# A change to a kernel

A Trainium2 kernel in raw Bass. Each change is traced through the code before it is run; then its result is given, and at the end why.

## The inputs

From the reference program:

~~~python
D_MODEL = 1024
BATCH = 1
SEQ = 512
DEPTH = 1
D_RNN = 1280
N_RNN_BLOCKS = 10
RNN_BLOCK = D_RNN // N_RNN_BLOCKS
RNN_CONV_WIDTH = 4
LRU_C = 8.0
N_HEADS = 8
HEAD_DIM = 128
D_ATTN = N_HEADS * HEAD_DIM
Q_BLOCK = 128
D_FF = 3 * D_MODEL
FFN_CONV_WIDTH = 3
RMS_EPS = 1e-6
SPLIT_SIZES = (D_RNN, D_RNN, D_ATTN, D_ATTN, D_ATTN, N_HEADS, 2 * D_MODEL)
D_IN = sum(SPLIT_SIZES)
N_MOD = 6
kernel_name = "hybrid_rglru_fox_convffn_adaln"
_drawn_inputs = setup_inputs
def setup_inputs(seed: int = 0) -> dict:
    key = jax.random.key(seed)
    ks = iter(jax.random.split(key, 40))
    nrm = lambda shape, s: jax.random.normal(next(ks), shape, jnp.float32) * s
    L = DEPTH
    a0 = jax.random.uniform(next(ks), (L, D_RNN), jnp.float32, 0.9, 0.999)
    return {
        "x": nrm((BATCH, SEQ, D_MODEL), 1.0),
        "c": nrm((BATCH, D_MODEL), 1.0),
        "w_ada": nrm((L, D_MODEL, N_MOD * D_MODEL), D_MODEL ** -0.5),
        "b_ada": nrm((L, N_MOD * D_MODEL), 0.01),
        "g_norm1": 1.0 + nrm((L, D_MODEL), 0.02),
        "w_in": nrm((L, D_MODEL, D_IN), D_MODEL ** -0.5),
        "w_rnn_conv": nrm((L, RNN_CONV_WIDTH, D_RNN), RNN_CONV_WIDTH ** -0.5),
        "b_rnn_conv": nrm((L, D_RNN), 0.01),
        "w_lru_a": nrm((L, N_RNN_BLOCKS, RNN_BLOCK, RNN_BLOCK), RNN_BLOCK ** -0.5),
        "b_lru_a": nrm((L, D_RNN), 0.01),
        "w_lru_i": nrm((L, N_RNN_BLOCKS, RNN_BLOCK, RNN_BLOCK), RNN_BLOCK ** -0.5),
        "b_lru_i": nrm((L, D_RNN), 0.01),
        "lru_lambda": jnp.log(a0) - jnp.log1p(-a0),
        "b_fgate": 3.0 + nrm((L, N_HEADS), 0.1),
        "w_proj_rnn": nrm((L, D_RNN, D_MODEL), D_RNN ** -0.5),
        "w_proj_attn": nrm((L, D_ATTN, D_MODEL), D_ATTN ** -0.5),
        "w_out": nrm((L, D_MODEL, D_MODEL), D_MODEL ** -0.5),
        "g_norm2": 1.0 + nrm((L, D_MODEL), 0.02),
        "w_ffn_up": nrm((L, D_MODEL, 2 * D_FF), D_MODEL ** -0.5),
        "w_ffn_conv": nrm((L, FFN_CONV_WIDTH, D_FF), FFN_CONV_WIDTH ** -0.5),
        "b_ffn_conv": nrm((L, D_FF), 0.01),
        "w_ffn_down": nrm((L, D_FF, D_MODEL), D_FF ** -0.5),
        "w_ada_final": nrm((D_MODEL, 2 * D_MODEL), D_MODEL ** -0.5),
        "b_ada_final": nrm((2 * D_MODEL,), 0.01),
        "g_final": 1.0 + nrm((D_MODEL,), 0.02),
    }
def setup_inputs(seed=0):
    import zlib
    import numpy as np
    out = dict(_drawn_inputs(seed))
    spreads = {}
    factors = {'b_ada': 3.691,
     'g_norm1': 5.088,
     'b_rnn_conv': 8.0,
     'b_lru_a': 35.389,
     'b_lru_i': 31.582,
     'b_fgate': 64.0,
     'g_norm2': 4.952,
     'b_ffn_conv': 37.322,
     'b_ada_final': 5.46,
     'g_final': 9.714}
    for name, (base, spread) in spreads.items():
        noise = np.random.default_rng([zlib.crc32(name.encode()), seed]).standard_normal(out[name].shape)
        drawn = base * np.exp(spread * noise) if base else spread * noise
        out[name] = __import__('jax').numpy.asarray(drawn.astype(out[name].dtype))
    for name, factor in factors.items():
        out[name] = (out[name] * factor).astype(out[name].dtype)
    return out
~~~

## The kernel

This version passes the check below. Parts that the changes do not touch are left out, as marked.

~~~python
import concourse.bass as bass
from concourse import mybir
from contextlib import ExitStack
FP32 = mybir.dt.float32
F32R = mybir.dt.float32r
BF16 = mybir.dt.bfloat16
ACT = mybir.ActivationFunctionType
ALU = mybir.AluOpType
AX_X = mybir.AxisListType.X
ds = bass.ds
P = 128
T = 512
NB = T // P
D = 1024
KD = D // P
DR = 1280
NR = DR // P
H = 8
DFF = 3 * D
NF = DFF // P
EPS = 1e-6
LRU_C = 8.0
MASKED = -1e30
RING = 2
# ... lines 25 to 28 left out
COL_FL = COL_Q + 3 * D
COL_MR = COL_FL + H
COL_MA = COL_MR + D
C_RNN = 0
C_MIX = C_RNN + NR
# ... lines 34 to 40 stand in the diff
V_BADA = 0
V_G1 = V_BADA + 5 * KD
V_CW = V_G1 + KD
V_ROWS_A = V_CW + 4 * NR
V_CB = V_ROWS_A
V_BA, V_BI, V_LAM = V_CB + NR, V_CB + 2 * NR, V_CB + 3 * NR
V_G2 = V_LAM + NR
V_ROWS_B = V_G2 + KD
V_FW = V_ROWS_B
V_FB = V_FW + 3 * NF
V_END = V_FB + NF
M_SH1, M_SC1, M_GT1, M_SH2, M_SC2 = (KD * v for v in range(5))
N_COLS, N_START = 10, 4
def hybrid_block(nc, x, c, w_ada, b_ada, g_norm1, w_in, w_rnn_conv, b_rnn_conv, w_lru_a, b_lru_a,
# ... lines 55 to 58 left out
    with ctx:
        def sem(name):
            return ctx.enter_context(nc.semaphore(name))
# ... lines 62 to 64 left out
        def at(name, kb, shape, dtype=FP32):
            return nc.alloc_sbuf_tensor_at(name, shape, dtype, offset=base + int(kb * KB))
        HI, LO = 0, 1
        h = at("h", 0, [P, 2, KD, T], F32R)
        wsplit = at("wsplit", 32, [P, RING, 2, 2048], F32R)
        wraw = at("wraw", 64, [P, RING, 2048])
# ... lines 71 to 77 stand in the diff
        yatt = at("yatt", 112, [P, 2, H, T], F32R)
        x1_nat = at("x1_nat", 128, [P, NB, D])
# ... lines 80 to 94 left out
        ada_diag = at("ada_diag", 178, [P, T])
# ... lines 96 to 100 left out
        ada2_diag = at("ada2_diag", 106, [P, T])
        ada2_diag_last = at("ada2_diag_last", 124, [P, T])
        ada2_split = at("ada2_split", 108, [P, 2, T], F32R)
        ada2_raw = [at("ada2_raw0", 120, [P, 4, T]), at("ada2_raw1", 136, [P, 4, T])]
        pt = at("pt", 160, [P, 2, 1280], F32R)
        vh = at("vh", 170, [P, 2, NB, 2 * P], F32R)
# ... lines 107 to 116 stand in the diff
        wraw_x = at("wraw_x", 80, [P, 2, 2048])
        wsplit_x = at("wsplit_x", 0, [P, 2, 2, 2048], F32R)
        act_x = at("act_x", 144, [P, 4, 2, T], F32R)
        bc = at("bc", 178, [P, 3, D])
        g_rows = at("g_rows", 190, [P, D])
# ... lines 122 to 128 left out
        ident = at("ident", 200, [P, P])
        ones = at("ones", 200.5, [P, P])
        identb = at("identb", 201, [P, P], BF16)
        maskb = at("maskb", 201.25, [P, P], BF16)
        vec = at("vec", 201.5, [P, V_END])
        mod = at("mod", 203, [P, 5 * KD])
# ... lines 135 to 139 left out
        def cols(a, n):
            return small[:, a:a + n]
        cact, csig, ccol = cols(0, KD), cols(8, KD), cols(152, KD)
# ... lines 143 to 160 stand in the diff
        w_adf_v = w_ada_final.rearrange("(k p) n -> p k n", p=P)
        w_pr_v = w_proj_rnn[0].rearrange("(k p) n -> p k n", p=P)
        w_pa_v = w_proj_attn[0].rearrange("(k p) n -> p k n", p=P)
        w_out_v = w_out[0].rearrange("(k p) n -> p k n", p=P)
# ... lines 165 to 168 left out
        x_v = x[0].rearrange("(b p) d -> p b d", p=P)
# ... lines 170 to 174 left out
        w_loaded = [sem(f"w_loaded{s}") for s in range(RING)]
        c_loaded = sem("c_loaded")
# ... lines 177 to 184 stand in the diff
        out_stored = sem("out_stored")
        w_hi = sem("w_hi")
        w_lo = sem("w_lo")
        w_used = sem("w_used")
        tile0 = sem("tile0")
# ... lines 190 to 205 left out
        xT_copied = sem("xT_copied")
        gs_done = sem("gs_done")
# ... lines 208 to 212 left out
        ada_mm = sem("ada_mm")
        ada_pick = sem("ada_pick")
        ada_sum = sem("ada_sum")
        ada_out = sem("ada_out")
# ... lines 217 to 257 left out
        mb_mul = sem("mb_mul")
        mb_add = sem("mb_add")
# ... lines 260 to 276 stand in the diff
        fconv0 = sem("fconv0")
        fconv_tap = sem("fconv_tap")
        fgelu = sem("fgelu")
        act_done = sem("act_done")
# ... lines 281 to 297 left out
        def landed(c0, i=0, stride=2):
            return 16 * (c0 // 2 + 1) + 8 * stride * i
# ... lines 300 to 306 stand in the diff
        S_AT = [(2, 0), (4, 0), (2, P), (3, 0)]
        S_ORDER = (0, 2, 3, 1)
# ... lines 309 to 311 left out
        PT_AT = {0: (5, 0, 0), 1: (6, 0, 4 * P), 3: (6, 3 * P, 7 * P), 2: (4, 2 * P, 8 * P)}
        SCALE = float(P) ** -0.5
# ... lines 314 to 317 left out
        def _(sp):
            def load(c0, i, src, k, n, stride=2):
                s = c0 % 2
                sp.wait_ge(w_lo, c0 + 1 + stride * i)
                sp.dma_start(wraw[:, s, 0:k * n].rearrange("p (k n) -> p k n", k=k), src)\
                  .then_inc(w_loaded[s], 16)
            def load_ada(idx, src, raw=(ada_raw[:, 0], ada_raw[:, 1])):
# ... lines 325 to 332 stand in the diff
                if n >= 6:
                    sp.wait_ge(ada_mm, 1)
                sp.dma_start(ada_first[:, n % 6],
                             cols_of(w_ada_v, T * (n // 2), T)[:, 4 * (n % 2):4 * (n % 2) + 4, :])\
# ... lines 337 to 341 left out
            for b in range(NB):
                sp.dma_start(x_nat[:, b], x_v[:, b]).then_inc(x_loaded[b], 16)
# ... lines 344 to 366 left out
            def load_nF(i4):
                row = nF_dram.rearrange("(a h) t -> a (h t)", a=1)[:, ds(i4 * (T // 2), 2 * T)]
                sp.dma_start(nFb[:, :, :].rearrange("p h t -> p (h t)"), row.broadcast_to([P, 2 * T]))\
                  .then_inc(nF_loaded, 16)
            load(C_ATT, 0, cols_of(w_in_v, COL_Q, 256), KD, 256)
            load(C_ATT + 1, 0, cols_of(w_in_v, COL_K, 256), KD, 256)
            load(C_ATT + 2, 0, cols_of(w_in_v, COL_V, 256), KD, 256)
            sp.wait_ge(fl_step, 6)
# ... lines 375 to 380 stand in the diff
                load_ada2(i4 // 2 + 3)
                load(C_ATT, i4, cols_of(w_in_v, COL_Q + 64 * i4, 256), KD, 256, 1)
                load(C_ATT + 1, i4, cols_of(w_in_v, COL_K + 64 * i4, 256), KD, 256, 1)
                load(C_ATT + 2, i4, cols_of(w_in_v, COL_V + 64 * i4, 256), KD, 256, 1)
                sp.wait_ge(s_add, 2 * i4)
                load_nF(i4)
            for i in range(1, H // 2):
                load_step(4 * i)
                if i < H // 2 - 1:
                    load_ada2(2 * i + 4)
# ... lines 391 to 401 stand in the diff
            load_up(0)
            for idx in range(10, 12):
                load_up(idx - 9)
                load_ada(idx, cols_of(w_ada_v, T * idx, T))
            with sp.Fori(3, 7) as i:
# ... lines 407 to 415 left out
            sp.wait_ge(act_lo, 8)
# ... lines 417 to 421 left out
            for b in range(NB):
                for half in range(2):
                    sp.wait_ge(o_done, 2 * b + half + 1)
                    cs = slice(T * half, T * half + T)
# ... lines 426 to 443 left out
        def _(ae):
            def hi(c0, i=0, n=2048, stride=2):
                s = c0 % 2
                ae.wait_ge(w_loaded[s], landed(c0, i, stride))
                ae.wait_ge(w_used, c0 + 1 + stride * i)
                ae.activation(wsplit[:, s, HI, 0:n], wraw[:, s, 0:n], ACT.Copy).then_inc(w_hi, 1)
# ... lines 450 to 467 left out
            for b in range(NB):
                ae.wait_ge(x_loaded[b], 16)
                ae.activation(sq1[:, b], x_nat[:, b], ACT.Square, accum_out=ss1[:, b:b + 1])\
                  .then_inc(ms1_sum, 1)
# ... lines 472 to 479 stand in the diff
            ae.activation(fws[:, HI].rearrange("p k h -> p (k h)"),
                          fw[:, :, :].rearrange("p k h -> p (k h)"), ACT.Copy).then_inc(fw_hi, 1)
            hi(C_RNN)
            for k in range(KD):
                ae.wait_ge(h_tmp, k + 1)
                ae.activation(h[:, HI, k], htmp[:, k % 2], ACT.Identity,
                              bias=mod[:, M_SH1 + k:M_SH1 + k + 1]).then_inc(h_hi, 1)
# ... lines 487 to 490 left out
            def conv_first(i, t):
# ... lines 492 to 497 left out
                ae.activation(xc[:, t], ps[:, t, :], ACT.Identity,
                              scale=vec[:, ds(V_CW + 3 * NR + t + 2 * i, 1)],
                              bias=vec[:, ds(V_CB + t + 2 * i, 1)]).then_inc(conv0, 1)
# ... lines 501 to 506 left out
            def gates_first(i):
                ae.wait_ge(gate_mm, 4 * i + 4)
                wait_from(ae, scan_done, 2 * i)
                for t in range(2):
                    ae.activation(ig[:, t], ps[:, 6 + t, :], ACT.Sigmoid,
                                  bias=vec[:, ds(V_BI + t + 2 * i, 1)]).then_inc(sig_done, 1)
                for t in range(2):
                    ae.activation(rg[:, t], ps[:, 4 + t, :], ACT.Sigmoid,
                                  bias=vec[:, ds(V_BA + t + 2 * i, 1)]).then_inc(sig_done, 1)
# ... lines 516 to 644 left out
            probs_hi(last, 0)
            hi(C_PRA + 1)
# ... lines 647 to 682 stand in the diff
                             (g_rows[:, :], g_final.rearrange("(a n) -> a n", a=1))):
                ae.dma_start(dst, src.broadcast_to([P, src.shape[1]])).then_inc(bc_loaded, 16)
            def down_hi(c0, i=0):
                s = c0 % 2
                ae.wait_ge(w_gated, c0 - C_DOWN + 1 + 2 * i)
                ae.wait_ge(w_used, c0 + 1 + 2 * i)
                ae.activation(wsplit[:, s, HI], wraw[:, s], ACT.Copy).then_inc(w_hi, 1)
                for u in range(2):
                    n = 2 * (c0 - C_DOWN) + u
                    ae.wait_ge(act_done, n + 1 + 4 * i)
                    ae.activation(act_s[:, 2 * (c0 % 2) + u, HI], act[:, n + 4 * i], ACT.Copy)\
                      .then_inc(act_hi, 1)
            def up_step(i, following, weights=True):
                if weights:
                    hi(C_UP + 1, i)
                for t in range(2):
                    if t == 0:
                        ae.wait_ge(tile0, first(C_UP, i))
                    else:
                        ae.wait_ge(w_used, whole(C_UP, i))
                    wait_from(ae, fgelu, 2 * i + t - 1)
                    ae.activation(cv[:, t], ps[:, t, :], ACT.Identity,
                                  scale=vec[:, ds(V_FW + 2 * NF + t + 2 * i, 1)],
                                  bias=vec[:, ds(V_FB + t + 2 * i, 1)]).then_inc(fconv0, 1)
                following(i)
                for t in range(2):
                    wait_from(ae, act_done, 2 * i + t - 1)
                    ae.wait_ge(fconv_tap, 4 * i + 2 * t + 2)
                    ae.activation(gg[:, t], cv[:, t], ACT.Gelu_apprx_tanh).then_inc(fgelu, 1)
# ... lines 712 to 736 left out
        def _(ve):
            F = FP32
            def lo(c0, i=0, n=2048, stride=2):
                s = c0 % 2
                ve.wait_ge(w_hi, c0 + 1 + stride * i)
                ve.tensor_tensor(wsplit[:, s, LO, 0:n], wraw[:, s, 0:n],
                                 wsplit[:, s, HI, 0:n].bitcast(F), ALU.subtract).then_inc(w_lo, 1)
# ... lines 744 to 766 left out
            def ada_halves(idx, acc, split):
                ve.wait_ge(ada_mm, idx)
                ve.wait_ge(ada_part, 8 * (idx - N_START) + ADA_FIRST + 8)
                ve.tensor_copy(split[:, HI], acc[:, :]).then_inc(ada_hl, 1)
# ... lines 771 to 776 left out
            def ada2(idx, k0, k1):
                ada_some(idx, k0, k1, ada2_raw, ada2_acc)
            def ada2_halves(idx):
                ada_halves(idx, ada2_acc, ada2_split)
# ... lines 781 to 798 stand in the diff
                ve.tensor_tensor(row, ps[:, 6, :], row, ALU.add).then_inc(ada_out, 1)
            newton_n = 0
            def newton(r, m):
                nonlocal newton_n
                t = newton_t[:, 0:r.shape[1]]
                for step in (lambda: ve.scalar_tensor_tensor(t, r, -0.5, r, ALU.mult, ALU.mult),
                             lambda: ve.tensor_tensor(t, t, m, ALU.mult),
                             lambda: ve.scalar_tensor_tensor(r, t, 1.5, r, ALU.add, ALU.mult)):
                    step().then_inc(newton_step, 1)
                    newton_n += 1
                    ve.wait_ge(newton_step, newton_n)
            ve.sem_inc(w_lo, RING)
# ... lines 811 to 947 left out
            for d in (13, 11, 9, 7, 5, 3, 1):
                lam_do(ve.tensor_tensor(lam_p, lam_p, lam_u, ALU.mult))
                lam_do(ve.tensor_scalar(lam_p, lam_p, 2.0 / d, None, ALU.add))
            lam_do(ve.tensor_tensor(lam_p, lam_p, lam_t, ALU.mult))
            lam_do(ve.tensor_scalar(lam_u, lam, -1.0, 0.0, ALU.mult, ALU.max))
            lam_do(ve.tensor_tensor(lam_p, lam_p, lam_u, ALU.add))
# ... lines 954 to 960 stand in the diff
            i = NR // 2 - 1
            lo(C_MIX + 1, 0, KD * P)
# ... lines 963 to 970 left out
            def gate_product(j, c0, i=0):
                ve.wait_ge(sigr_done, j + 1)
                ve.wait_ge(w_used, whole(c0, i))
# ... lines 974 to 1013 left out
            def scores_add(i, t):
                if t == 0:
                    ve.wait_ge(nF_loaded, 16 * i)
                for turn, qb in enumerate(S_ORDER):
                    n = P * (qb + 1)
                    bank, a = S_AT[qb]
# ... lines 1020 to 1032 left out
            def probs_lo(i, t):
                for g, (bank, a, n, to) in enumerate(PT_EVAC):
                    ve.wait_ge(pt_hi, 6 * (i - 1) + 3 * t + g + 1)
                    ve.tensor_tensor(pt[:, LO, to:to + n], ps[:, bank, a:a + n],
                                     pt[:, HI, to:to + n].bitcast(F), ALU.subtract).then_inc(pt_lo, 1)
            def y_lo(i, t):
                ve.wait_ge(ya_hi, 2 * (i - 1) + t + 1)
                ve.tensor_tensor(yatt[:, LO, 2 * (i - 1) + t], ps[:, 7, :],
                                 yatt[:, HI, 2 * (i - 1) + t].bitcast(F), ALU.subtract).then_inc(ya_lo, 1)
            def att_step(i, sums=True):
                a, b = 2 * i + 4, 2 * i + 5
                scores_add(i, 0)
                lo(C_ATT, i, stride=4)
# ... lines 1046 to 1052 stand in the diff
                y_lo(i, 0)
                probs_lo(i, 1)
                if sums:
# ... lines 1056 to 1062 left out
                if sums:
                    ada2(a, 7, 8)
                    ada2_halves(a)
                    ada2(b, 0, 3)
# ... lines 1067 to 1073 stand in the diff
                    ada2_halves(b)
                v_lo(i, 1)
            lo(C_ATT + 1)
# ... lines 1077 to 1082 left out
            ada2(4, 7, 8)
            ada2_halves(4)
# ... lines 1085 to 1091 stand in the diff
            v_lo(0, 1)
            with ve.Fori(1, H // 2 - 1) as i:
                att_step(i)
            att_step(H // 2 - 1, sums=False)
# ... lines 1096 to 1101 left out
            probs_lo(last, 0)
            lo(C_PRA + 1)
# ... lines 1104 to 1112 stand in the diff
                    if t == 0:
                        ve.wait_ge(tile0, first(C_PRA + cc))
                    else:
                        ve.wait_ge(w_used, whole(C_PRA + cc))
                    ve.wait_ge(siga_done, jt + 1)
                    ve.tensor_tensor(mt[:, t], ps[:, 2 * (cc % 2) + t, :], sig_a[:, jt], ALU.mult)\
                      .then_inc(mb_mul, 1)
                    ve.wait_ge(mb_mul, jt + 1)
                    ve.tensor_tensor(mt[:, t], mt[:, t], merged_a[:, jt], ALU.add).then_inc(mb_add, 1)
                for t in range(2):
                    jt = 2 * cc + t
# ... lines 1124 to 1174 stand in the diff
                w = wraw[:, s].rearrange("p (u n) -> p u n", u=2)
                ve.tensor_tensor(w, w, bc[:, 0:1].broadcast_to([P, 2, D]), ALU.mult).then_inc(w_gated, 1)
            def gate_down_x(n):
                ve.wait_ge(wx_loaded[n], 16)
                w = wraw_x[:, n].rearrange("p (u n) -> p u n", u=2)
                ve.tensor_tensor(w, w, bc[:, 0:1].broadcast_to([P, 2, D]), ALU.mult).then_inc(wx_gated, 1)
            def down_lo_x(n):
# ... lines 1182 to 1184 left out
                for u in range(2):
                    ve.wait_ge(actx_hi, 2 * n + u + 1)
                    ve.tensor_tensor(act_x[:, 2 * n + u, LO], act[:, NF - 4 + 2 * n + u],
                                     act_x[:, 2 * n + u, HI].bitcast(F), ALU.subtract).then_inc(actx_lo, 1)
# ... lines 1189 to 1196 left out
            def up_step(i, following, idx=None, weights=True):
                if weights:
                    lo(C_UP + 1, i)
                for t in range(2):
                    if t == 1 and idx is not None:
                        ada(idx)
                    ve.wait_ge(fconv0, 2 * i + t + 1)
                    for d in range(1, 3):
                        if d > 1:
                            ve.wait_ge(fconv_tap, 4 * i + 2 * t + d - 1)
                        ve.scalar_tensor_tensor(cv[:, t, d:T], ps[:, t, 0:T - d],
                                                vec[:, ds(V_FW + (2 - d) * NF + t + 2 * i, 1)],
                                                cv[:, t, d:T], ALU.mult, ALU.add).then_inc(fconv_tap, 1)
                following(i)
                for t in range(2):
                    ve.wait_ge(fgelu, 2 * i + t + 1)
                    if t == 0:
                        ve.wait_ge(tile0, first(C_UP + 1, i))
                    else:
                        ve.wait_ge(w_used, whole(C_UP + 1, i))
                    ve.tensor_tensor(act[:, 2 * i + t], gg[:, t], ps[:, 2 + t, :], ALU.mult)\
                      .then_inc(act_done, 1)
                if idx is not None:
                    ada_store_row(idx)
            up_step(0, lambda i: lo(C_UP + 2, i))
            ve.wait_ge(bc_loaded, 48)
            with ve.Fori(1, 7) as i:
                up_step(i, lambda i: lo(C_UP + 2, i), 9 + i)
            ve.wait_ge(ada_out, 16)
            ve.scalar_tensor_tensor(bc[:, 2], bc[:, 2], 1.0, g_rows[:, :], ALU.add, ALU.mult).then_inc(bc_done, 1)
            with ve.Fori(7, NF // 2 - 1) as i:
                up_step(i, lambda i: lo(C_UP + 2, i))
# ... lines 1229 to 1244 left out
            for b in range(NB):
                for half in range(2):
                    n, cs = 2 * b + half, slice(T * half, T * half + T)
# ... lines 1248 to 1267 left out
        def _(te):
            def mm3(dst, lhs, rhs, start, stop):
                te.matmul(dst, lhs(LO), rhs(HI), start=start, stop=False)
                te.matmul(dst, lhs(HI), rhs(LO), start=False, stop=False)
                return te.matmul(dst, lhs(HI), rhs(HI), start=False, stop=stop)
            def w_tile(s, k, t, n):
                return lambda part: wsplit[:, s, part, k * n + P * t:k * n + P * t + P]
            def features(x_, k):
                return lambda part: x_[:, part, k]
            def project(c0, x_, bank, t, n=256, kk=KD, ready=None):
                for k in range(kk):
                    if ready:
                        ready(k)
                    ins = mm3(ps[:, bank, :], w_tile(c0 % 2, k, t, n), features(x_, k), k == 0, k == kk - 1)
                return ins
            def project2(c0, x_, bank, ready):
                for k in range(KD):
                    ready(k)
                    for t in range(2):
                        ins = mm3(ps[:, bank + t, :], w_tile(c0 % 2, k, t, 256), features(x_, k),
                                  k == 0, k == KD - 1)
                        if k == KD - 1:
                            ins.then_inc(tile0 if t == 0 else w_used, 1)
# ... lines 1291 to 1303 left out
            def keep_clock(n, bank=0):
                for _ in range(n):
                    te.matmul(ps[:, bank, 0:P], ones[:, :], ident[:, :], start=True, stop=True)
# ... lines 1307 to 1492 left out
            def pra_first(k0, k1, t):
                for k in range(k0, k1):
                    te.wait_ge(ya_lo, k + 1)
                    ins = mm3(ps[:, t, :], w_tile(C_PRA % 2, k, t, 256), features(yatt, k), k == 0, k == KD - 1)
# ... lines 1497 to 1508 left out
            for t in range(2):
                pra_first(H - 1, H, t).then_inc(tile0 if t == 0 else w_used, 1)
            for cc in range(1, 4):
                te.wait_ge(w_lo, whole(C_PRA + cc))
                for t in range(2):
                    jt = 2 * cc + t
                    if cc == 1:
                        te.wait_ge(s_add, 4 * H)
# ... lines 1517 to 1569 stand in the diff
            with te.Fori(7, NF // 2) as i:
                up_step(i)
            def down_half(s, u, b, half, start, stop):
                return mm3(ps[:, 2 * b + half, :], lambda part: act_s[:, 2 * s + u, part, P * b:P * b + P],
                           lambda part: wsplit[:, s, part, D * u + T * half:D * u + T * half + T], start, stop)
            def down_chunk(c0, i=0, start=False):
                te.wait_ge(w_lo, whole(c0, i))
                te.wait_ge(act_lo, 2 * (c0 - C_DOWN) + 2 + 4 * i)
                for u in range(2):
                    for b in (2, 3, 0, 1):
                        if start and u == 0 and b == 2:
                            te.wait_ge(ada_out, 16)
                        if start and u == 0 and b == 0:
                            te.wait_ge(act_done, NF)
                        for half in range(2):
                            ins = down_half(c0 % 2, u, b, half, start and u == 0, False)
# ... lines 1586 to 1597 left out
            for b in range(NB):
                for half in range(2):
                    for u in range(2):
                        down_half((C_END - 1) % 2, u, b, half, False, False)
                    for n in range(2):
# ... lines 1603 to 1605 left out
                        for u in range(2):
                            ins = down_half_x(n, u, b, half, n == 1 and u == 1)
# ... lines 1608 to 1625 left out
~~~

## The check

Each version is built for the chip and then run in the instruction-level simulator with its race detector on. The run must end, and the outputs must be finite and agree with the reference within bounds. A version can fail by a data race, a semaphore race, a deadlock, NaN or inf, wrong values, a read of memory that it has not written, or a refusal by the build. The simulator fills memory that was never written with NaN and refuses most reads of bytes that still belong to an earlier tile.

## Change 1, to the kernel above

~~~diff
--- before.py
+++ after.py
@@ -34,7 +34,7 @@
 C_ATT = C_MIX + 2 * KD
 C_PRA = C_ATT + 4 * H // 2
 C_OUT = C_PRA + KD // 2
-C_UP = C_OUT + KD // 2
+C_UP = C_OUT + 2
 C_DOWN = C_UP + NF
 C_END = C_DOWN + NF // 2 - 2
 N_DOWN = C_END - C_DOWN
@@ -71,7 +71,8 @@
         yrnn = at("yrnn", 80, [P, 2, NR, T], F32R)
         qk = at("qk", 80, [P, 2, 2, 2, T], F32R)
         sig_a = at("sig_a", 96, [P, KD, T])
-        x1T = at("x1T", 80, [P, KD, T])
+        wsplit_o = at("wsplit_o", 80, [P, 2, 2, 2048], F32R)
+        wraw_o = at("wraw_o", 160, [P, 2, 2048])
         act = at("act", 80, [P, NF, T])
         x_nat = at("x_nat", 112, [P, NB, D])
         xT_out = at("xT_out", 80, [P, KD, T])
@@ -107,10 +108,9 @@
         prob = at("prob", 178, [P, 2, 1280])
         nFb = at("nFb", 188, [P, 2, T])
         mt = at("mt", 180, [P, 2, T])
-        sq2 = at("sq2", 178, [P, 2, T])
-        sqacc = at("sqacc", 182, [P, T])
-        diag = at("diag", 184, [P, T])
+        xn = at("xn", 178, [P, 2, D])
         htmp2 = at("htmp2", 186, [P, 2, T])
+        g1row = at("g1row", 194, [P, D])
         cv = at("cv", 144, [P, 2, T])
         gg = at("gg", 148, [P, 2, T])
         act_s = at("act_s", 160, [P, 4, 2, T], F32R)
@@ -143,18 +143,18 @@
         gs1 = cols(16, KD)
         gs2 = cols(24, KD)
         ss1, rs1 = cols(32, NB), cols(36, NB)
-        ss2, rs2 = cols(40, NB), cols(44, NB)
+        ms2, rs2 = cols(40, NB), cols(44, NB)
         ms3, rs3 = cols(48, NB), cols(52, NB)
         lam_a, lam_e, lam_t, lam_u, lam_p = (cols(56 + NR * j, NR) for j in range(5))
         sp_m8, sp_p4 = cols(106, NR), cols(116, NR)
         ss3 = cols(136, 2 * NB)
+        ss2 = cols(144, 2 * NB)
         newton_t = cols(126, NB)
         nmx = at("nmx", 205.125, [P, 2, NB])
         psum_row = at("psum_row", 205.25, [P, 2, NB])
         rsum = at("rsum", 205.375, [P, 2, NB])
         ones_r = at("ones_r", 205.5, [P, P], F32R)
         ps = ctx.enter_context(nc.psum_tensor("ps", [P, 8, T], FP32))
-        xT_dram = nc.dram_tensor("xT_dram", [P, KD, T], FP32).ap()
         nF_dram = nc.dram_tensor("nF_dram", [H, T], FP32).ap()
         w_in_v = w_in[0].rearrange("(k p) n -> p k n", p=P)
         w_ada_v = w_ada[0].rearrange("(k p) n -> p k n", p=P)
@@ -177,8 +177,9 @@
         ada_first_loaded = [sem(f"ada_first_loaded{n}") for n in range(2 * N_START)]
         ada_loaded = [sem(f"ada_loaded{s}") for s in range(2)]
         lru_loaded = sem("lru_loaded")
-        xT_stored = sem("xT_stored")
-        xT_loaded = sem("xT_loaded")
+        xr_loaded = sem("xr_loaded")
+        g1_loaded = sem("g1_loaded")
+        wo_loaded = [sem(f"wo_loaded{n}") for n in range(2)]
         nF_stored = sem("nF_stored")
         nF_loaded = sem("nF_loaded")
         bc_loaded = sem("bc_loaded")
@@ -260,17 +261,18 @@
         mb_hi = sem("mb_hi")
         mb_lo = sem("mb_lo")
         bc_done = sem("bc_done")
+        o_gated = sem("o_gated")
+        ox_gated = sem("ox_gated")
+        ox_hi = sem("ox_hi")
+        ox_lo = sem("ox_lo")
+        out_mm = sem("out_mm")
         x1_done = sem("x1_done")
-        sq_done = sem("sq_done")
-        sq_added = sem("sq_added")
-        x1n_mm = sem("x1n_mm")
-        x1n_done = sem("x1n_done")
-        ms2_mm = sem("ms2_mm")
+        ms2_sum = sem("ms2_sum")
         ms2_mean = sem("ms2_mean")
         ms2_sqrt = sem("ms2_sqrt")
         rs2_done = sem("rs2_done")
-        diag_done = sem("diag_done")
-        rs2_mm = sem("rs2_mm")
+        xn_done = sem("xn_done")
+        xn_mm = sem("xn_mm")
         h2_tmp = sem("h2_tmp")
         h2_hi = sem("h2_hi")
         h2_lo = sem("h2_lo")
@@ -300,7 +302,7 @@
         def whole(c0, i=0, stride=2):
             return c0 + RING + 1 + stride * i
         def first(c0, i=0, stride=2):
-            return c0 + 1 - (2 * KD if c0 >= C_ATT - 4 else 0) + stride * i
+            return c0 + 1 - (2 * KD if c0 >= C_ATT - 4 else 0) - (2 if c0 >= C_UP else 0) + stride * i
         def wait_from(eng, s, value):
             if not isinstance(value, int) or value > 0:
                 eng.wait_ge(s, value)
@@ -325,8 +327,9 @@
                 for s in range(2):
                     sp.wait_ge(ada_part, 8 * (idx - N_START) + ADA_FIRST + 4 * s - 4)
                     sp.dma_start(raw[s], src[:, 4 * s:4 * s + 4, :]).then_inc(ada_loaded[s], 16)
-            def load_ada2(idx):
-                load_ada(idx, cols_of(w_ada_v, T * idx, T), (ada2_raw[0][:, :, :], ada2_raw[1][:, :, :]))
+            def load_ada2(n):
+                col = 4 if n == 4 else 5 if n == N_COLS - 1 else n + 1
+                load_ada(n, cols_of(w_ada_v, T * col, T), (ada2_raw[0][:, :, :], ada2_raw[1][:, :, :]))
             def cols_of(v, col, n):
                 return v[:, :, ds(col, n)]
             def load_first(n):
@@ -375,6 +378,7 @@
             sp.dma_start(nF_dram, nF[:, :]).then_inc(nF_stored, 16)
             sp.wait_ge(nF_stored, 16)
             load_nF(0)
+            sp.dma_start(g1row[:, :], b_ada[:, 2 * D:3 * D].broadcast_to([P, D])).then_inc(g1_loaded, 16)
             load_ada2(4)
             def load_step(i4):
                 load(C_ATT - 1, i4, cols_of(w_in_v, COL_MA - 256 + 64 * i4, 256), KD, 256, 1)
@@ -391,11 +395,14 @@
             load(C_PRA - 1, 0, cols_of(w_in_v, COL_MA + 768, 256), KD, 256)
             for cc in range(4):
                 load(C_PRA + cc, 0, cols_of(w_pa_v, 256 * cc, 256), KD, 256)
+            for half in range(2):
+                load(C_OUT + half, 0, w_out_v[:, 0:4, T * half:T * half + T], 4, T)
             sp.wait_ge(pv_mm, H)
-            sp.wait_ge(xT_stored, 16)
-            sp.dma_start(x1T[:, :, :], xT_dram).then_inc(xT_loaded, 16)
-            for cc in range(4):
-                load(C_OUT + cc, 0, cols_of(w_out_v, 256 * cc, 256), KD, 256)
+            for half in range(2):
+                sp.dma_start(wraw_o[:, half].rearrange("p (k n) -> p k n", k=4),
+                             w_out_v[:, 4:8, T * half:T * half + T]).then_inc(wo_loaded[half], 16)
+            sp.wait_ge(w_used, whole(C_PRA + 3))
+            sp.dma_start(x1_nat[:, :, :], x_v).then_inc(xr_loaded, 16)
             def load_up(i):
                 load(C_UP, i, cols_of(w_up_v, 256 * i, 256), KD, 256)
                 load(C_UP + 1, i, cols_of(w_up_v, DFF + 256 * i, 256), KD, 256)
@@ -472,8 +479,6 @@
             for k in range(KD):
                 ae.wait_ge(xT_mm, k + 1)
                 ae.activation(xT_out[:, k], ps[:, 2 + k % 4, :], ACT.Copy).then_inc(xT_copied, 1)
-            ae.wait_ge(xT_copied, KD)
-            ae.dma_start(xT_dram, xT_out[:, :, :]).then_inc(xT_stored, 16)
             ae.wait_ge(ms1_mean, 1)
             ae.activation(rs1, ss1, ACT.Sqrt).then_inc(ms1_sqrt, 1)
             ae.wait_ge(small_loaded, 32)
@@ -647,36 +652,51 @@
             y_hi(last, 0)
             probs_hi(last, 1)
             y_hi(last, 1)
+            def out_hi(half):
+                ae.wait_ge(o_gated, half + 1)
+                hi(C_OUT + half)
             for cc in range(4):
-                if cc:
+                if cc == 3:
+                    out_hi(0)
+                elif cc:
                     hi(C_PRA + 1 + cc)
                 for t in range(2):
                     jt = 2 * cc + t
                     ae.wait_ge(mb_add, jt + 1)
                     ae.activation(h[:, HI, jt], mt[:, t], ACT.Copy).then_inc(mb_hi, 1)
-            def x1_rows(half):
-                for b in range(NB):
-                    ae.wait_ge(x1n_mm, 4 * half + b + 1)
-                    ae.activation(x1_nat[:, b, T * half:T * half + T], ps[:, 4 + b, :], ACT.Copy)\
-                      .then_inc(x1n_done, 1)
-            for cc in range(4):
-                hi(C_OUT + 1 + cc)
-                for t in range(2):
-                    jt = 2 * cc + t
-                    wait_from(ae, sq_added, jt - 1)
-                    ae.wait_ge(x1_done, jt + 1)
-                    ae.activation(sq2[:, t], x1T[:, jt], ACT.Square).then_inc(sq_done, 1)
-                if cc == 2:
-                    x1_rows(0)
-            ae.wait_ge(ms2_mean, 1)
-            ae.activation(rs2, ss2, ACT.Sqrt).then_inc(ms2_sqrt, 1)
+            out_hi(1)
+            for half in range(2):
+                ae.wait_ge(ox_gated, half + 1)
+                ae.activation(wsplit_o[:, half, HI], wraw_o[:, half], ACT.Copy).then_inc(ox_hi, 1)
+            hi(C_UP)
             hi(C_UP + 1)
-            for k in range(KD):
-                ae.wait_ge(h2_tmp, k + 1)
-                ae.activation(h[:, HI, k], htmp2[:, k % 2], ACT.Identity,
-                              bias=mod[:, M_SH2 + k:M_SH2 + k + 1]).then_inc(h2_hi, 1)
-            x1_rows(1)
-            ae.wait_ge(h2_lo, KD)
+            def x1_squares(b):
+                for half in range(2):
+                    n = 2 * b + half
+                    ae.wait_ge(x1_done, n + 1)
+                    ae.activation(ps[:, n, :], x1_nat[:, b, T * half:T * half + T], ACT.Square,
+                                  accum_out=ss2[:, n:n + 1]).then_inc(ms2_sum, 1)
+                ae.wait_ge(ms2_mean, 2 * b + 2)
+                ae.activation(rs2[:, b:b + 1], ms2[:, b:b + 1], ACT.Sqrt).then_inc(ms2_sqrt, 1)
+            def h2_high(b):
+                for half in range(2):
+                    n = 2 * b + half
+                    ae.wait_ge(xn_mm, n + 1)
+                    wait_from(ae, h2_lo, n - 1)
+                    for j in range(4):
+                        k = 4 * half + j
+                        ae.activation(htmp2[:, half, P * j:P * j + P], ps[:, n, P * j:P * j + P], ACT.Identity,
+                                      scale=gs2[:, k:k + 1], bias=mod[:, M_SH2 + k:M_SH2 + k + 1])\
+                          .then_inc(h2_tmp, 1)
+                    ae.wait_ge(h2_tmp, 4 * n + 4)
+                    ae.activation(h[:, HI, 4 * half:4 * half + 4, P * b:P * b + P],
+                                  htmp2[:, half].rearrange("p (k t) -> p k t", k=4), ACT.Copy).then_inc(h2_hi, 1)
+            x1_squares(0)
+            for b in range(1, NB):
+                x1_squares(b)
+                h2_high(b - 1)
+            h2_high(NB - 1)
+            ae.wait_ge(h2_lo, 2 * NB)
             for dst, src in ((bc[:, 0], b_ada[:, 5 * D:6 * D]),
                              (bc[:, 1:3].rearrange("p v d -> p (v d)"),
                               b_ada_final.rearrange("(a n) -> a n", a=1)),
@@ -781,18 +801,23 @@
             def ada_first_sums(acc, quarters, before):
                 ada_sums(acc, [(4 * (q % 2) + k, (ada_first_loaded[q], 16) if k == 0 else None, ada_first[:, q % 6, k])
                                for q in quarters for k in range(4)], before)
-            def ada_store(idx, bank=6, picked=ada_diag):
-                ve.wait_ge(ada_mm, idx + 1)
+            def ada_store(n, bank=6, picked=ada_diag, col=None):
+                col = n if col is None else col
+                ve.wait_ge(ada_mm, n + 1)
                 ve.tensor_tensor(picked[:, :].rearrange("p (j n) -> p j n", j=4),
                                  ps[:, bank, :].rearrange("p (j n) -> p j n", j=4),
                                  ident[:, :].rearrange("p (a n) -> p a n", a=1).broadcast_to([P, 4, P]),
                                  ALU.mult).then_inc(ada_pick, 1)
-                ve.wait_ge(ada_pick, idx + 1)
-                m = mod[:, ds(4 * idx, 4)]
+                ve.wait_ge(ada_pick, n + 1 if col is n else n)
+                m = mod[:, ds(4 * col, 4)]
                 ve.tensor_reduce(m, picked[:, :].rearrange("p (j n) -> p j n", j=4), AX_X, ALU.add)\
                   .then_inc(ada_sum, 1)
-                ve.wait_ge(ada_sum, idx + 1)
-                ve.tensor_tensor(m, m, vec[:, ds(V_BADA + 4 * idx, 4)], ALU.add).then_inc(ada_out, 1)
+                ve.wait_ge(ada_sum, n + 1 if col is n else n)
+                ve.tensor_tensor(m, m, vec[:, ds(V_BADA + 4 * col, 4)], ALU.add).then_inc(ada_out, 1)
+            def gate1_store(n, half):
+                ve.wait_ge(ada_mm, n + 1)
+                row = g1row[:, T * half:T * half + T]
+                ve.tensor_tensor(row, ps[:, 7, :], row, ALU.add).then_inc(ada_out, 1)
             def ada_store_row(idx):
                 ve.wait_ge(ada_mm, idx + 1)
                 row = bc[:, :, :].rearrange("p v d -> p (v d)")[:, ds(T * idx - T * N_COLS, T)]
@@ -954,7 +979,6 @@
             lam_do(ve.tensor_scalar(sp_m8, lam_p, -LRU_C, None, ALU.mult))
             lam_do(ve.tensor_scalar(sp_p4, lam_p, LRU_C / 2, None, ALU.mult))
             assert n == LAM_STEPS
-            ve.wait_ge(xT_stored, 16)
             ve.wait_ge(h_tmp, KD)
             with ve.Fori(1, NR // 2) as i:
                 rnn_step(i)
@@ -1046,7 +1070,10 @@
                 probs_norm(i, 0)
                 scores_add(i, 1)
                 probs_norm(i, 1)
-                ada_store(a - 1, 7, ada2_diag if sums else ada2_diag_last)
+                if sums:
+                    ada_store(a - 1, 7, ada2_diag, a)
+                else:
+                    gate1_store(a - 1, 1)
                 probs_lo(i, 0)
                 lo(C_ATT + 1, i, stride=4)
                 qk_lo(i, 0, 0)
@@ -1067,7 +1094,7 @@
                 qk_lo(i, 1, 1)
                 lo(C_ATT + 3, i, stride=4)
                 if sums:
-                    ada_store(a, 7, ada2_diag)
+                    ada_store(a, 7, ada2_diag, a + 1)
                 v_lo(i, 0)
                 if sums:
                     ada2(b, 3, 8)
@@ -1085,7 +1112,8 @@
             ada2(5, 0, 3)
             qk_lo(0, 1, 1)
             lo(C_ATT + 3)
-            ada_store(4, 7, ada2_diag)
+            ve.wait_ge(g1_loaded, 16)
+            gate1_store(4, 0)
             v_lo(0, 0)
             ada2(5, 3, 8)
             ada2_halves(5)
@@ -1104,9 +1132,28 @@
             y_lo(last, 0)
             probs_lo(last, 1)
             y_lo(last, 1)
+            def gate_out(half):
+                ve.wait_ge(w_loaded[half], landed(C_OUT + half))
+                w = wraw[:, half].rearrange("p (k n) -> p k n", k=4)
+                row = g1row[:, T * half:T * half + T].rearrange("p (a n) -> p a n", a=1)
+                ve.tensor_tensor(w, w, row.broadcast_to([P, 4, T]), ALU.mult).then_inc(o_gated, 1)
+            def gate_out_x(half):
+                ve.wait_ge(wo_loaded[half], 16)
+                w = wraw_o[:, half].rearrange("p (k n) -> p k n", k=4)
+                row = g1row[:, T * half:T * half + T].rearrange("p (a n) -> p a n", a=1)
+                ve.tensor_tensor(w, w, row.broadcast_to([P, 4, T]), ALU.mult).then_inc(ox_gated, 1)
+            def out_lo_x(half):
+                ve.wait_ge(ox_hi, half + 1)
+                ve.tensor_tensor(wsplit_o[:, half, LO], wraw_o[:, half], wsplit_o[:, half, HI].bitcast(F),
+                                 ALU.subtract).then_inc(ox_lo, 1)
             for cc in range(4):
                 if cc:
                     lo(C_PRA + 1 + cc)
+                if cc == 2:
+                    ve.wait_ge(ada_out, N_COLS)
+                    gate_out(0)
+                if cc == 3:
+                    gate_out(1)
                 for t in range(2):
                     jt = 2 * cc + t
                     wait_from(ve, mb_lo, jt - 1)
@@ -1124,51 +1171,54 @@
                     ve.wait_ge(mb_hi, jt + 1)
                     ve.tensor_tensor(h[:, LO, jt], mt[:, t], h[:, HI, jt].bitcast(F), ALU.subtract)\
                       .then_inc(mb_lo, 1)
-            ve.wait_ge(ada_out, 10)
             ve.scalar_tensor_tensor(gs2, mod[:, M_SC2:M_SC2 + KD], 1.0, vec[:, V_G2:V_G2 + KD],
                                     ALU.add, ALU.mult).then_inc(gs_done, 1)
-            ve.wait_ge(xT_loaded, 16)
-            for cc in range(4):
-                lo(C_OUT + 1 + cc)
-                for t in range(2):
-                    jt = 2 * cc + t
-                    if t == 0:
-                        ve.wait_ge(tile0, first(C_OUT + cc))
-                    else:
-                        ve.wait_ge(w_used, whole(C_OUT + cc))
-                    ve.scalar_tensor_tensor(x1T[:, jt], ps[:, 2 * (cc % 2) + t, :],
-                                            mod[:, M_GT1 + jt:M_GT1 + jt + 1], x1T[:, jt],
-                                            ALU.mult, ALU.add).then_inc(x1_done, 1)
-                for t in range(2):
-                    jt = 2 * cc + t
-                    ve.wait_ge(sq_done, jt + 1)
-                    if jt == 0:
-                        ve.tensor_copy(sqacc[:, :], sq2[:, 0]).then_inc(sq_added, 1)
-                    else:
-                        ve.wait_ge(sq_added, jt)
-                        ve.tensor_tensor(sqacc[:, :], sqacc[:, :], sq2[:, t], ALU.add).then_inc(sq_added, 1)
-            ve.wait_ge(ms2_mm, 1)
-            ve.tensor_scalar(ss2, ps[:, 2, 0:NB], 1.0 / D, EPS, ALU.mult, ALU.add).then_inc(ms2_mean, 1)
-            ve.wait_ge(ms2_sqrt, 1)
-            ve.reciprocal(rs2, rs2).then_inc(rs2_done, 1)
-            ve.wait_ge(rs2_done, 1)
-            newton(rs2, ss2)
-            for b in range(NB):
-                ve.tensor_scalar(diag[:, P * b:P * b + P], ident[:, :], rs2[:, b:b + 1], None, ALU.mult)\
-                  .then_inc(diag_done, 1)
-            ve.wait_ge(rs2_mm, 1)
-            ve.wait_ge(gs_done, 2)
-            def h2_low(k):
-                ve.wait_ge(h2_hi, k + 1)
-                ve.scalar_tensor_tensor(h[:, LO, k], htmp2[:, k % 2], mod[:, M_SH2 + k:M_SH2 + k + 1],
-                                        h[:, HI, k].bitcast(F), ALU.add, ALU.subtract).then_inc(h2_lo, 1)
-            for k in range(KD):
-                wait_from(ve, h2_lo, k - 1)
-                ve.scalar_tensor_tensor(htmp2[:, k % 2], x1T[:, k], gs2[:, k:k + 1], ps[:, 3, :],
-                                        ALU.mult, ALU.mult).then_inc(h2_tmp, 1)
-                if k:
-                    h2_low(k - 1)
-            h2_low(KD - 1)
+            gate_out_x(0)
+            lo(C_OUT + 1)
+            gate_out_x(1)
+            out_lo_x(0)
+            out_lo_x(1)
+            lo(C_UP)
+            lo(C_UP + 1)
+            def x1_block(b):
+                for half in range(2):
+                    n, cs = 2 * b + half, slice(T * half, T * half + T)
+                    ve.wait_ge(out_mm, n + 1)
+                    ve.tensor_tensor(x1_nat[:, b, cs], ps[:, n, :], x1_nat[:, b, cs], ALU.add).then_inc(x1_done, 1)
+            def rs2_block(b):
+                ve.wait_ge(ms2_sum, 2 * b + 2)
+                ve.tensor_tensor(ms2[:, b:b + 1], ss2[:, 2 * b:2 * b + 1], ss2[:, 2 * b + 1:2 * b + 2], ALU.add)\
+                  .then_inc(ms2_mean, 1)
+                ve.wait_ge(ms2_mean, 2 * b + 1)
+                ve.tensor_scalar(ms2[:, b:b + 1], ms2[:, b:b + 1], 1.0 / D, EPS, ALU.mult, ALU.add)\
+                  .then_inc(ms2_mean, 1)
+                ve.wait_ge(ms2_sqrt, b + 1)
+                ve.reciprocal(rs2[:, b:b + 1], rs2[:, b:b + 1]).then_inc(rs2_done, 1)
+                ve.wait_ge(rs2_done, b + 1)
+                newton(rs2[:, b:b + 1], ms2[:, b:b + 1])
+                wait_from(ve, xn_mm, 2 * b - 2)
+                for half in range(2):
+                    cs = slice(T * half, T * half + T)
+                    ve.tensor_scalar(xn[:, b % 2, cs], x1_nat[:, b, cs], rs2[:, b:b + 1], None, ALU.mult)\
+                      .then_inc(xn_done, 1)
+            def h2_low(b):
+                for half in range(2):
+                    n = 2 * b + half
+                    ve.wait_ge(h2_hi, n + 1)
+                    ve.tensor_tensor(h[:, LO, 4 * half:4 * half + 4, P * b:P * b + P],
+                                     htmp2[:, half].rearrange("p (k t) -> p k t", k=4),
+                                     h[:, HI, 4 * half:4 * half + 4, P * b:P * b + P].bitcast(F), ALU.subtract)\
+                      .then_inc(h2_lo, 1)
+            ve.wait_ge(xr_loaded, 16)
+            x1_block(0)
+            rs2_block(0)
+            for b in range(1, NB):
+                x1_block(b)
+                if b > 1:
+                    h2_low(b - 2)
+                rs2_block(b)
+            h2_low(NB - 2)
+            h2_low(NB - 1)
             def gate_down(c0, i=0):
                 s = c0 % 2
                 ve.wait_ge(w_loaded[s], landed(c0, i))
@@ -1517,53 +1567,66 @@
                     else:
                         te.wait_ge(mb_mul, jt - 3)
                     project(C_PRA + cc, yatt, 2 * (cc % 2) + t, t).then_inc(tile0 if t == 0 else w_used, 1)
-            def x1_transposes(half, blocks=range(NB)):
-                for b in blocks:
+            def out_chunk(half):
+                te.wait_ge(w_lo, whole(C_OUT + half))
+                for b in (2, 3, 0, 1):
+                    if b < 2:
+                        te.wait_ge(mb_mul, 2 * b + half + 5)
+                    for k in range(4):
+                        if b == 2 and half == 0:
+                            te.wait_ge(mb_lo, k + 1)
+                        ins = mm3(ps[:, 2 * b + half, :], lambda part: h[:, part, k, P * b:P * b + P],
+                                  lambda part: wsplit[:, half, part, T * k:T * k + T], k == 0, False)
+                ins.then_inc(w_used, 1)
+            def out_block(b):
+                for half in range(2):
+                    te.wait_ge(ox_lo, half + 1)
+                    for k in range(4, KD):
+                        ins = mm3(ps[:, 2 * b + half, :], lambda part: h[:, part, k, P * b:P * b + P],
+                                  lambda part: wsplit_o[:, half, part, T * (k - 4):T * (k - 4) + T],
+                                  False, k == KD - 1)
+                    ins.then_inc(out_mm, 1)
+            def xn_transposes(b):
+                for half in range(2):
+                    te.wait_ge(xn_done, 2 * b + half + 1)
                     for j in range(4):
-                        ins = te.transpose(ps[:, 4 + b, P * j:P * j + P], x1T[:, 4 * half + j, P * b:P * b + P],
+                        k = 4 * half + j
+                        ins = te.transpose(ps[:, 2 * b + half, P * j:P * j + P], xn[:, b % 2, P * k:P * k + P],
                                            ident[:, :])
-                    ins.then_inc(x1n_mm, 1)
-            for cc in range(4):
-                te.wait_ge(w_lo, whole(C_OUT + cc))
-                for t in range(2):
-                    jt = 2 * cc + t
-                    bank = 2 * (cc % 2) + t
-                    if cc < 2:
-                        te.wait_ge(mb_mul, 5 + jt)
-                    else:
-                        te.wait_ge(x1_done, jt - 3)
-                    project(C_OUT + cc, h, bank, t, ready=(lambda k: te.wait_ge(mb_lo, k + 1)) if jt == 0 else None)\
-                        .then_inc(tile0 if t == 0 else w_used, 1)
-                    if jt == 4:
-                        te.wait_ge(x1_done, 4)
-                        x1_transposes(0)
-            te.wait_ge(x1n_done, NB)
-            te.wait_ge(x1_done, KD)
-            x1_transposes(1, (0, 1))
-            te.wait_ge(sq_added, KD)
-            for b in range(NB):
-                ins = te.matmul(ps[:, 2, b:b + 1], sqacc[:, P * b:P * b + P], ones[:, 0:1], start=True, stop=True)
-            ins.then_inc(ms2_mm, 1)
-            x1_transposes(1, (2,))
-            keep_clock(8)
-            te.wait_ge(diag_done, NB)
-            te.matmul(ps[:, 3, :], ones[:, :], diag[:, :], start=True, stop=True).then_inc(rs2_mm, 1)
-            x1_transposes(1, (3,))
-            keep_clock(8)
-            def up_step(i, peeled=False):
+                    ins.then_inc(xn_mm, 1)
+            out_chunk(0)
+            out_chunk(1)
+            te.wait_ge(mb_lo, KD)
+            out_block(0)
+            for b in range(1, NB):
+                out_block(b)
+                xn_transposes(b - 1)
+            def up_step(i):
                 te.wait_ge(w_lo, whole(C_UP, i))
-                if peeled:
-                    project2(C_UP, h, 0, lambda k: te.wait_ge(h2_lo, k + 1))
-                else:
-                    te.wait_ge(fconv_tap, 4 * i)
-                    project(C_UP, h, 0, 0).then_inc(tile0, 1)
-                    project(C_UP, h, 1, 1).then_inc(w_used, 1)
+                te.wait_ge(fconv_tap, 4 * i)
+                project(C_UP, h, 0, 0).then_inc(tile0, 1)
+                project(C_UP, h, 1, 1).then_inc(w_used, 1)
                 te.wait_ge(w_lo, whole(C_UP + 1, i))
-                wait_from(te, act_done, 2 * i)
+                te.wait_ge(act_done, 2 * i)
                 project(C_UP + 1, h, 2, 0).then_inc(tile0, 1)
                 project(C_UP + 1, h, 3, 1).then_inc(w_used, 1)
-            up_step(0, peeled=True)
-            te.wait_ge(x1n_done, 2 * NB)
+            def up_half(c0, bank, t, a):
+                for k in range(KD):
+                    ins = mm3(ps[:, bank, a:a + 256], w_tile(c0 % 2, k, t, 256),
+                              lambda part: h[:, part, k, a:a + 256], k == 0, k == KD - 1)
+                return ins
+            te.wait_ge(w_lo, whole(C_UP))
+            te.wait_ge(h2_lo, 4)
+            for t in range(2):
+                up_half(C_UP, t, t, 0)
+            xn_transposes(NB - 1)
+            te.wait_ge(w_lo, whole(C_UP + 1))
+            for t in range(2):
+                up_half(C_UP + 1, 2 + t, t, 0)
+            te.wait_ge(h2_lo, 2 * NB)
+            for c0, bank in ((C_UP, 0), (C_UP + 1, 2)):
+                for t in range(2):
+                    up_half(c0, bank + t, t, 256).then_inc(tile0 if t == 0 else w_used, 1)
             with te.Fori(1, 7) as i:
                 up_step(i)
                 ada_total(9 + i)
~~~

### Trace

1. Hunks in order.
 - Constants: `C_UP = C_OUT + 2`, so chunk numbers run C_PRA=42, C_OUT=46, C_UP=48, C_DOWN=72.
 - Buffers: `x1T`, `sq2`, `sqacc` and `diag` go. `wsplit_o` (80-112 KB), `wraw_o` (160-176), `xn` (178-186) and `g1row` (194-198) come. `ss2` becomes `ms2` plus a new `ss2`.
 - Semaphores: `xT_stored`, `xT_loaded`, `ms2_mm`, `diag_done`, `rs2_mm` and the sq and x1n sets go; `xr_loaded`, `g1_loaded`, `wo_loaded`, `o_gated`, `ox_*`, `out_mm`, `xn_*` and `ms2_sum` come. `first` subtracts 2 from C_UP on.
 - SP: new ada column order, gate row load, two C_OUT chunks, two `wraw_o` loads, x reloaded into `x1_nat`.
 - ACT: xT store removed; `out_hi`, `ox_hi`, `hi(C_UP)`, `hi(C_UP + 1)`, squares and h2 per block.
 - DVE: `ada_store` with `col`, `gate1_store`, gating of w_out, `lo(C_UP)`, `lo(C_UP + 1)`, x1, rs2 and h2 per block.
 - PE: `out_chunk`, `out_block`, `xn_transposes`, `up_half` into banks 0-3.

2. Ada order. Does each n still reach its column? `load_ada2` maps n=4 to column 4, 9 to 5, and 5..8 to 6..9. On DVE, `att_step(1)` stores n=5 in column 6 and n=6 in 7; `att_step(2)` stores 7 in 8 and 8 in 9; `att_step(3)` runs `gate1_store(9, 1)`. `ada_pick` stands at 4 after the first four and n=4 adds none, so n=5 gives 5, which is `ada_pick, n`. `ada_out` totals 10, which `ve.wait_ge(ada_out, N_COLS)` meets. PE's own waits around bank 7 lie in left-out lines.

3. Buffers. `wraw_o` lies over `pt` (160-170) and `vh` (170-178), whose matmul readers end at `sp.wait_ge(pv_mm, H)`. `wsplit_o[:, 1]` covers `sig_a` (96-112), but its writer waits for `ox_gated` 2, issued by DVE after the last `sig_a` multiply. `x1_nat` (128-144) overlaps `yatt`; its load waits for `whole(C_PRA + 3)`=48, after the last `yatt` projection. `xn` overlaps `mt`, whose last readers come before `mb_lo` 8 on DVE. What else stands at 194-198 is left out.

4. Chunk counts through w_out. `load(C_OUT)` waits for `w_lo` 47, reached by `lo(44)` with the two initial increments. `gate_out(0)` waits for `w_loaded[0]` 384. `out_hi(0)` waits for `o_gated` 1 and `w_used` 47. `lo(C_OUT)` brings `w_lo` to 49, which is `whole(46)`. `out_hi(1)` waits for `w_used` 48; `lo(C_OUT + 1)` gives 50. Each `out_chunk` adds one `w_used` and no `tile0`; `tile0` is 30 after C_PRA+3, and `first(C_UP)` = 48+1-16-2 = 31. These close.

5. PSUM in w_out. Banks 0-3 wait for `mb_mul` 5..8, the reads of jt=4..7. Banks 4-7 begin after `mb_lo` 1, which DVE signals after `y_lo(last, 1)` and the `probs_lo` reads. Each bank holds one group, opened with `k == 0` in `out_chunk` and closed in `out_block`; no write intervenes. These close on the printed lines.

6. Block loop, possible cycle? For b=1: ACT squares block 1 and waits for `ms2_mean` 4; DVE `rs2_block(1)` needs `ms2_sum` 4 and no transposes. ACT then runs `h2_high(0)` on `xn_mm` 1 and 2, which PE issues after `out_block(1)`. For b=3: DVE `h2_low(1)` waits for `h2_hi` 4 from `h2_high(1)`, which ACT issues before `x1_squares(3)`; it needs `xn_mm` 4, given after `out_block(2)`. At the end PE waits for `h2_lo` 4, transposes block 3, and ACT `h2_high(3)` has `h2_lo` 5 and 6 from `h2_low(2)`. No cycle. `xn` slot reuse is held by `xn_mm` 2b-2, and `htmp2` reuse by `h2_lo` n-1.

7. `gs2`: DVE writes it and ACT now reads it without `gs_done` 2. The chain is `gs2`, later DVE `xn_done`, PE `xn_mm`, ACT. The Trainium skill calls the Vector queue strict FIFO and says a following op ordinarily waits for the pipe to empty, though not as a visibility fence. No fault is claimed here.

8. `up_half`: columns 0:256 finish their group before columns 256:512 open another in the same bank. The Trainium skill's PSUM page says `first_mm` clears bits, not data, so the finished half stays. Banks 0-3 are free at `h2_lo` 4.

9. Up weights on DVE. The new lines run `lo(C_UP)` and `lo(C_UP + 1)` before `x1_block(0)`: `w_lo` goes 50 → 51 → 52. Does the later code still split C_UP+1? The unchanged DVE line is `up_step(0, lambda i: lo(C_UP + 2, i))`, and `def up_step(i, following, idx=None, weights=True)` opens with `if weights: lo(C_UP + 1, i)`. No hunk lies between the DVE hunk ending at `h2_low(NB - 1)` and the PE hunk; the header offsets agree (+47 at 1124, 3 lines added, +50 at 1517). So `lo(C_UP + 1, 0)` is issued a second time. In the old code the C_OUT loop ended with `lo(C_OUT + 4)`=`lo(C_UP)`, so `up_step(0)` made the only C_UP+1 split.

10. What the second split touches. It waits for `w_hi` 50, long satisfied, then reads `wraw[:, 1]` and `wsplit[:, 1, HI]`, writes `wsplit[:, 1, LO]`, and raises `w_lo` once more.
 - PE: `up_half(C_UP + 1, ...)` reads `wsplit[:, 1]`, first for columns 0:256, then after `h2_lo` 8 for 256:512. The second split follows `h2_low(NB - 1)` on DVE with no wait on `w_used` 52, so its write stands unordered against these reads.
 - SP: `load_up(1)` loads chunk C_UP+1, i=1 into `wraw[:, 1]` on `w_lo` ≥ 48+1+1+2 = 52, met by the first split. That DMA waits for nothing the second split does, so it can write `wraw[:, 1]` before or during the second read.

11. Consequences. With the DMA landed early, LO becomes new raw minus old HI, and PE uses it for the second half: wrong values as well. The extra count also lets every later `w_lo` wait pass one chunk early. Nothing stalls from a count too high, so a hang is not what comes of it at this point.

12. Weighing: most new accesses close, the gating and per-block LayerNorm path included. The duplicated `lo(C_UP + 1)` is certain on every schedule, and its conflicts, DVE write against PE read in `wsplit[:, 1, LO]` and SP DMA write against DVE read in `wraw[:, 1]`, have no ordering wait. With the race detector on, a data race should be reported before outputs are compared; the disturbed `w_lo` count and wrong numbers rank behind it.

Verdict before the run: it fails with a data race (chance of passing: 4 in 100).

### Result

The version failed with a data race.

~~~text
RaceCondition: Single-core race (core 0)
READ(wraw_51) without proper synchronization with prior op WRITE(wraw_51) that updates w_loaded1 to 416, but this READ only waited on w_loaded1 >= 400. The prior op is SDMA packets on HWDGE queue of SP (qSPDynamicHW) engines 0,1,2,3,4,5,6,7,8,9,10,11,12,13,14,15 (#95 on engine 0).
Prior Instruction I-309 :  SP DMACopy wait:S[w_lo]>=52 out=[dt.float32@wraw_51_set+2048:[[4096, 128], [256, 8], [1, 256]]] in=[dt.float32@in_w_ffn_up_set+3328:[[6144, 128], [786432, 8], [1, 256]]] queue=qSPDynamicHW mode=Copy oob_is_err=True cce_op=AluOpType.bypass single_packet=False ant_dge_precooked=True  update:S[w_loaded1]+=16
Current Instruction I-2577 : DVE TensorTensor wait:S[w_hi]>=50 out=[dt.float32r@wsplit_50_set+6144:[[8192, 128], [1, 2048]]] in=[dt.float32@wraw_51_set+2048:[[4096, 128], [1, 2048]], dt.float32@wsplit_50_set+4096:[[8192, 128], [1, 2048]]] op=AluOpType.subtract  update:S[w_lo]++1
~~~

## Trying a fix

Steps 9 and 10 found it: DVE I-2577 is the repeated `lo(C_UP + 1)`. It reads `wraw_51`, counting only `w_loaded1` 400, against SP's load I-309, which brings 416. A repair must split once; `weights=False` in `up_step(0)` keeps the early split ahead of `x1_block(0)`.

~~~diff
--- before.py
+++ after.py
@@ -1269,5 +1269,5 @@
                 if idx is not None:
                     ada_store_row(idx)
-            up_step(0, lambda i: lo(C_UP + 2, i))
+            up_step(0, lambda i: lo(C_UP + 2, i), weights=False)
             ve.wait_ge(bc_loaded, 48)
             with ve.Fori(1, 7) as i:
~~~

With one split, `w_lo` stands at 52 until `lo(C_UP + 2, 0)` raises it to 53, so the later waits count their own chunks again, and nothing rewrites `wsplit[:, 1, LO]` under the matmuls. The early 52 still lets SP issue `load_up(1)` and `load_ada(10)` sooner; the place of `ada_raw` is left out, so an overlap there remains the main risk, likely a small one. Chance of passing: 87 in 100.

The patched version passed the check.

The pass confirms that the second split was the fault and that no other fault shows in the simulator, the doubt about where `ada_raw` lies included; that doubt rested on left-out lines. The patched version was not run on a chip. The patch cures the fault and gives up nothing of the change. Dropping the early `lo(C_UP + 1)` before `x1_block(0)` would also leave one split, but would give up its early place.

## Why change 1 failed

The deciding rule comes from the code: `w_lo` is the credit that lets SP overwrite a raw slot, so a split that raises it must run once for each chunk, and a read of the slot after the count that releases it is not ordered against the reload. Before the change the only split of this chunk stood in `up_step(0)`, and the reload waited for it.

A chip could compute wrong values (not run). The Trainium skill's DMA page makes the completion semaphore the ordering to rely on, so new raw minus old HI may reach `wsplit` before PE's second-half reads.

The trace in hindsight. The forecast before the first run was right. Step 9 decided it, by finding the second `lo(C_UP + 1, 0)`, and step 10 named the DMA and the count that releases it. Step 12 misnames the norm: `rs2_block` scales by the reciprocal of the root of the mean square and subtracts no mean, so it is an RMS norm and not a LayerNorm. The further conflict in step 10, the DVE write to `wsplit[:, 1, LO]` against PE's reads, is not in the message; the patched version lacks it, since the second split is gone. The pass settles, for the simulator only, the doubts of steps 2, 3 and 7: PE's waits around bank 7, the neighbours of 194-198 and the read of `gs2`. Steps 2 and 3 said their deciding lines were left out.

To carry over. When a change moves a chunk's split ahead of a step that also splits it, count that chunk's splits on each engine and check the value at which the raw slot's reload is released.
